# A change to a kernel

A Trainium2 kernel in raw Bass. Each change is traced through the code before it is run; then its result is given, and at the end why.

## The inputs

From the reference program:

~~~python
D_MODEL = 1024
BATCH = 1
SEQ = 1024
DEPTH = 2
GRID_W = 64
CTX_LEN = 256
N_MIXERS = 2
WIDTH = D_MODEL
NA_HEADS = 16
NA_HEAD_DIM = WIDTH // NA_HEADS
NA_WIN_R = 8
NA_WIN_C = 16
DIFF_HEADS = 8
DIFF_HEAD_DIM = WIDTH // (2 * DIFF_HEADS)
Q_BLOCK = 128
ROPE_BASE = 10000.0
LN_EPS = 1e-5
DEEPNORM_ALPHA = (2.0 * DEPTH) ** 0.25
DEEPNORM_BETA = (8.0 * DEPTH) ** -0.25
N_NA_LAYERS = (DEPTH + 1) // 2
N_DIFF_LAYERS = DEPTH // 2
kernel_name = 'hybrid_natten_diffattn_dit'
_drawn_inputs = setup_inputs
def setup_inputs(seed: int = 0) -> dict:
    key = jax.random.key(seed)
    ks = jax.random.split(key, 13)
    f32 = jnp.float32
    x = jax.random.normal(ks[0], (BATCH, SEQ, D_MODEL), f32)
    c = jax.random.normal(ks[1], (BATCH, D_MODEL), f32)
    ctx = jax.random.normal(ks[2], (BATCH, CTX_LEN, D_MODEL), f32)
    c_ctx = jax.random.normal(ks[3], (D_MODEL,), f32)
    w_mod = jax.random.normal(ks[4], (DEPTH, D_MODEL, 3 * D_MODEL), f32) * (0.5 * D_MODEL ** -0.5)
    b_mod = 0.02 * jax.random.normal(ks[5], (DEPTH, 3 * D_MODEL), f32)
    w_in = jax.random.normal(ks[6], (DEPTH, D_MODEL, 4 * WIDTH), f32) * (D_MODEL ** -0.5)
    w_out = jax.random.normal(ks[7], (DEPTH, WIDTH, D_MODEL), f32) * (WIDTH ** -0.5 * DEEPNORM_BETA)
    ln_g = 1.0 + 0.02 * jax.random.normal(ks[8], (DEPTH, D_MODEL), f32)
    ln_b = 0.02 * jax.random.normal(ks[9], (DEPTH, D_MODEL), f32)
    na_rpb = 0.1 * jax.random.normal(ks[10], (N_NA_LAYERS, NA_HEADS, 2 * NA_WIN_R - 1, 2 * NA_WIN_C - 1), f32)
    diff_lambda = 0.1 * jax.random.normal(ks[11], (N_DIFF_LAYERS, 4, DIFF_HEAD_DIM), f32)
    diff_subln_g = 1.0 + 0.02 * jax.random.normal(ks[12], (N_DIFF_LAYERS, 2 * DIFF_HEAD_DIM), f32)
    return {'x': x, 'c': c, 'ctx': ctx, 'c_ctx': c_ctx, 'w_mod': w_mod, 'b_mod': b_mod,
            'w_in': w_in, 'w_out': w_out, 'ln_g': ln_g, 'ln_b': ln_b, 'na_rpb': na_rpb,
            'diff_lambda': diff_lambda, 'diff_subln_g': diff_subln_g}
def setup_inputs(seed=0):
    import zlib
    import numpy as np
    out = dict(_drawn_inputs(seed))
    spreads = {}
    factors = {'b_mod': 4.179, 'na_rpb': 22.377, 'diff_lambda': 4.286, 'diff_subln_g': 31.224}
    for name, (base, spread) in spreads.items():
        noise = np.random.default_rng([zlib.crc32(name.encode()), seed]).standard_normal(out[name].shape)
        drawn = base * np.exp(spread * noise) if base else spread * noise
        out[name] = jnp.asarray(drawn.astype(out[name].dtype))
    for name, factor in factors.items():
        out[name] = (out[name] * factor).astype(out[name].dtype)
    return out
~~~

## The kernel

This version passes the check below. Parts that the changes do not touch are left out, as marked.

~~~python
import math
from contextlib import ExitStack
import concourse.bass as bass
import numpy as np
from concourse import mybir
P = 128
D = 1024
SEQ = 1024
CTX = 256
TOK = SEQ + CTX
KT = D // P
NCH = D // P
LAT_TILES, CTX_TILES = SEQ // P, CTX // P
TOK_TILES = LAT_TILES + CTX_TILES
# ... lines 15 to 24 left out
CELL = BAND * STRIP
BANDS, STRIPS = ROWS // BAND, GRID_W // STRIP
# ... lines 27 to 34 left out
INNER, EDGE = 0, 1
# ... lines 36 to 45 left out
GROUPS = [(0, 512), (512, 512), (1024, 256)]
BLOCKS = [2 * D, D, 0, 3 * D]
SWAP16 = [i ^ 16 for i in range(32)]
CREDIT = 1
AHEAD = 4
ROW_PAD = P
def f(ap):
    return ap.bitcast(F32)
class Memory:
    def __init__(self, nc, stack):
# ... lines 56 to 62 left out
        self.q_stack = sb("q_stack", [P, 2, TOK], F32R)
# ... lines 64 to 77 left out
        self.psum = stack.enter_context(nc.psum_tensor("acc", [P, 8, 512], F32))
    def bank(self, b, width=512):
# ... lines 80 to 82 left out
class TokenRows:
    def __init__(self, nc, stack, l, kept):
        sb = lambda n, shape: stack.enter_context(nc.sbuf_tensor(f"{n}{l}", shape, F32))
        own = sb("token_rows", [P, TOK_TILES - len(kept), D])
        self.rows = [own[:, i, :] for i in range(TOK_TILES - len(kept))] + kept
        tmp = sb("token_tmp", [P, 2, 512])
        self.tmp = [tmp[:, i, :] for i in range(2)]
class OutputRows:
    def __init__(self, nc, stack, l, conds):
        sb = lambda n, shape: stack.enter_context(nc.sbuf_tensor(f"{n}{l}", shape, F32))
# ... lines 93 to 96 left out
        self.cols = sb("cols_in", [P, P])
class NearMemory:
# ... lines 99 to 101 left out
    def place(self, nc, stack):
        sb = lambda n, shape, dt=F32: stack.enter_context(nc.sbuf_tensor("near_" + n, shape, dt))
# ... lines 104 to 111 left out
class FarMemory:
    def __init__(self, nc, stack):
        sb = lambda n, shape, dt=F32: stack.enter_context(nc.sbuf_tensor("far_" + n, shape, dt))
# ... lines 115 to 122 left out
def modulation(nc, m, stack, near, first_rows, w_mod, cond_in, b_cols_in, lam_in, sub_in, ident_in, biases, load_tile, load_weights):
# ... lines 124 to 131 left out
    row_ready, turned, cols_done = sem("row"), sem("turned"), sem("cols")
# ... lines 133 to 137 left out
    with nc.Block() as block:
# ... lines 139 to 170 left out
        def _(v):
# ... lines 172 to 186 left out
            nc.vector.tensor_tensor(sums[:, 0:1], sums[:, 3:4], sums[:, 2:3], ALU.subtract).then_inc(dve, 1)
# ... lines 188 to 195 left out
            cols = m.bank(6, 64).rearrange("p (k c) -> p c k", c=2)
            for cnd in range(2):
                nc.vector.tensor_tensor(m.mod_cols[:, 0, cnd, :], cols[:, cnd, 0:2 * KT], m.b_cols[:, 0, :], ALU.add)\
# ... lines 199 to 203 left out
        def _(pe):
            pe.wait_ge(cond_ready, 1)
            for n in range(PIECES):
                k, j = n // 2, n % 2
                pe.wait_ge(w_in[n % NS], 16 * (n // NS + 1))
                for half in range(2):
                    mm = nc.tensor.matmul(m.psum[0:2, 2 * j + half, :], m.cond_act[:, :, k],
                                          slots[n % NS][:, half * 512:(half + 1) * 512],
# ... lines 212 to 218 left out
class Bias:
# ... lines 220 to 223 left out
    def expand(self, engine):
        for rows in range(2):
            for r in range(BAND):
                src = self.by_column[rows, :, :, :, BAND - 1 - r:BAND - 1 - r + K_ROWS, :]
                dst = self.by_query[rows, r * STRIP:(r + 1) * STRIP]
                engine.dma_start(dst.rearrange("c s h n -> c (s h) n"), src.rearrange("c s h d j -> c (s h) (d j)"))\
# ... lines 230 to 232 left out
def bias_parts():
    parts = [[] for kind in range(KINDS)]
    for b in range(ROW_BLOCKS):
        for half in range(2):
            band = b * 2 + half
            first, last = max(band - 1, 0), min(band + 1, BANDS - 1)
            rows = EDGE if band in (0, BANDS - 1) else INNER
            for s in range(2):
                for kind in range(KINDS):
                    strip = s + 2 * (0, 1, COL_BLOCKS - 1)[kind]
                    low, high = max(strip - 1, 0), min(strip + 1, STRIPS - 1)
                    cols = EDGE if strip in (0, STRIPS - 1) else INNER
                    at = kind * K_STRIPS + low - K_STRIP0[(0, 1, COL_BLOCKS - 1)[kind]]
                    parts[kind].append((half * 64 + s * CELL, b, at, high - low + 1, first - K_BAND0[b], last - first + 1,
                                        rows, cols * NEAR + low - strip + 1, first - band + 1))
    return parts
class LateModulation:
# ... lines 250 to 254 left out
        self.acc = [near.late_acc[:, i, :] for i in range(2)]
# ... lines 256 to 284 left out
    def take_row(self, act, c, bank):
        act.wait_ge(self.row_stored, CREDIT + c * 16)
        act.wait_ge(self.reduced, CREDIT + c * 1 + 1)
        self.nc.scalar.activation(self.row, self.m.psum[0:2, bank, :], ACT.Copy, scale=0.5).then_inc(self.row_ready, 1)
# ... lines 289 to 293 left out
class Tokens:
    def __init__(self, nc, m, stack, l, rows):
# ... lines 296 to 298 left out
        self.turned, self.modulated, self.hi_done, self.lo_done = sem("turned"), sem("modulated"), sem("hi"), sem("lo")
# ... lines 300 to 307 left out
    def modulate(self, act, g, k):
        n, w, cnd = g * KT + k, GROUPS[g][1], g // 2
        cols = self.m.mod_cols[:, self.l, cnd, :]
# ... lines 311 to 313 left out
        self.nc.scalar.activation(self.tmp[n % 2][:, 0:w], self.m.bank(TOKEN_BANKS[self.l][n % 4], w), ACT.Identity,
                                  scale=cols[:, KT + k:KT + k + 1], bias=cols[:, k:k + 1]).then_inc(self.modulated, 1)
    def split(self, v, g, k):
        n, (t0, w) = g * KT + k, GROUPS[g]
        hi, tmp = self.m.h_hi[:, k, t0:t0 + w], self.tmp[n % 2][:, 0:w]
        v.wait_ge(self.modulated, n + 1)
        self.nc.vector.tensor_copy(hi, tmp).then_inc(self.hi_done, 1)
        v.wait_ge(self.hi_done, n + 1)
        self.nc.vector.tensor_tensor(self.m.h_lo[:, k, t0:t0 + w], tmp, f(hi), ALU.subtract).then_inc(self.lo_done, 1)
# ... lines 323 to 328 left out
class Projection:
    def __init__(self, nc, m, stack, l, w_in):
# ... lines 331 to 335 left out
        self.evac, self.tanh_done, self.gate_done = sem("evac"), sem("tanh"), sem("gate_done")
        self.v_turned, self.v_ready, self.k_ready = sem("v_turned"), sem("v_ready"), sem("k_ready")
        lat_only = l == DEPTH - 1
        self.q_groups = 2 if lat_only else 3
        sizes = [3, 3, self.q_groups, self.q_groups]
        self.cum = [sum(sizes[:b + 1]) for b in range(4)]
        self.G = self.cum[-1]
        self.groups = [(b, g) for b in range(4) for g in range(sizes[b])]
        self.gate_groups = list(range(self.cum[2], self.G))
# ... lines 345 to 359 left out
    def split_hi_part(self, act, c, b):
        act.wait_ge(self.w_loaded[b % 2], CREDIT + c * 32 + 16 * (b // 2 + 1))
        if b >= 2:
            act.wait_ge(self.proj, CREDIT + c * self.G + ([0] + self.cum)[b - 1])
        self.nc.scalar.activation(self.m.w_hi[:, b % 2, :, :], self.m.w_raw[:, b % 2, :, :], ACT.Copy)\
            .then_inc(self.w_hi, 1)
    def split_lo_part(self, v, c, b):
        v.wait_ge(self.w_hi, CREDIT + c * 4 + (b + 1))
        self.nc.vector.tensor_tensor(self.m.w_lo[:, b % 2, :, :], self.m.w_raw[:, b % 2, :, :],
                                     f(self.m.w_hi[:, b % 2, :, :]), ALU.subtract).then_inc(self.w_split, 1)
    def product(self, pe, c, j):
        self.product_part(pe, c, j, 0, KT)
    def product_part(self, pe, c, j, first, last):
        nc, m = self.nc, self.m
        b, g = self.groups[j]
        t0, w = GROUPS[g]
# ... lines 376 to 379 left out
        for k in range(first, last):
            for i, (wt, ht) in enumerate(((m.w_hi, m.h_hi), (m.w_hi, m.h_lo), (m.w_lo, m.h_hi))):
                mm = nc.tensor.matmul(m.bank(self.bank_of(j), w), wt[:, b % 2, k, :], ht[:, k, t0:t0 + w],
# ... lines 383 to 385 left out
    def turn_v(self, pe, c, n):
        pe.wait_ge(self.evac, CREDIT + c * self.evacs + (self.v_turns[n][0] + 1))
        if n >= 2:
            pe.wait_ge(self.v_ready, CREDIT + c * self.v_parts * self.NV + self.v_parts * (n - 1))
        for i, t0 in enumerate(self.v_turns[n][1]):
            mm = self.nc.tensor.transpose(self.m.psum[:, 4 + n % 2, i * P:(i + 1) * P], self.m.k_raw[:, t0:t0 + P],
                                          self.m.ident[:, :])
        mm.then_inc(self.v_turned, 1)
    def evacuate(self, act, c, j):
        b, g = self.groups[j]
        t0, w = GROUPS[g]
        dst = (self.m.k_raw, self.m.k_raw, self.m.y)[b]
        act.wait_ge(self.proj, CREDIT + c * self.G + (j + 1))
        if b == 1:
            act.wait_ge(self.v_turned, CREDIT + c * self.NV + self.turned_by[g])
        self.nc.scalar.activation(dst[:, t0:t0 + w], self.m.bank(self.bank_of(j), w), ACT.Copy,
                                  scale=SCALE if b == 2 else 1.0).then_inc(self.evac, 1)
    def duplicate_k(self, act, c, h):
        act.wait_ge(self.k_own, CREDIT + c * self.k_owns[0] + self.k_owns[1])
        own, other = slice(64 * h, 64 * h + 64), slice(64 - 64 * h, 128 - 64 * h)
        self.nc.scalar.activation(self.m.k_dup[other, h, :, :], f(self.m.k_dup[own, h, :, :]), ACT.Copy)\
            .then_inc(self.k_ready, 1)
    def gate_tanh(self, act, c, j):
        t0, w = GROUPS[self.groups[j][1]]
        act.wait_ge(self.proj, CREDIT + c * self.G + (j + 1))
        self.nc.scalar.activation(self.m.gate[:, t0:t0 + w], self.m.bank(self.bank_of(j), w), ACT.Tanh, scale=0.5)\
            .then_inc(self.tanh_done, 1)
    def gate_silu(self, v, c, j):
        g = self.groups[j][1]
        t0, w = GROUPS[g]
        v.wait_ge(self.tanh_done, CREDIT + c * self.q_groups + (g + 1))
        self.nc.vector.scalar_tensor_tensor(self.m.gate[:, t0:t0 + w], self.m.gate[:, t0:t0 + w], 1.0,
                                            self.m.bank(self.bank_of(j), w), ALU.add, ALU.mult)\
            .then_inc(self.gate_done, 1)
class NearProjection(Projection):
    def __init__(self, nc, m, near, stack, w_in):
# ... lines 422 to 427 left out
        self.evacs, self.v_parts = 3, 2
        self.splits = 2 * (self.cum[2] - 3)
        self.k_own, self.k_owns = self.x_lo, (self.splits, 6)
    def bank_of(self, j):
        if j < 3:
            return 7
        return (j - 3) % 4 if j < self.cum[2] else (6, 7, 7)[j - self.cum[2]]
    def bank_free(self, pe, c, j):
        if j == 0:
            pe.wait_ge(self.gate_done, CREDIT + c * self.q_groups)
        elif j < 3:
            pe.wait_ge(self.evac, CREDIT + c * self.evacs + j)
        elif 7 <= j < self.cum[2]:
# ... lines 441 to 446 left out
    def values_hi(self, act, c, n):
        act.wait_ge(self.v_turned, CREDIT + c * self.NV + (n + 1))
        for h in range(2):
            src, hi, lo = self.turned_values(n, h)
            self.nc.scalar.activation(hi, src, ACT.Copy, scale=0.5).then_inc(self.v_hi, 1)
    def values_lo(self, v, c, n):
        for h in range(2):
            v.wait_ge(self.v_hi, CREDIT + c * 2 * self.NV + (2 * n + 2))
            src, hi, lo = self.turned_values(n, h)
            self.nc.vector.scalar_tensor_tensor(lo, src, 0.5, f(hi), ALU.mult, ALU.subtract).then_inc(self.v_ready, 1)
    def split_views(self, j, h):
        m, (b, g) = self.m, self.groups[j]
        t0, w = GROUPS[g]
        own, other = slice(64 * h, 64 * h + 64), slice(64 - 64 * h, 128 - 64 * h)
        src = m.psum[own, self.bank_of(j), 0:w]
        if b == 1:
            return src, m.k_dup[own, h, 0, t0:t0 + w], m.k_dup[own, h, 1, t0:t0 + w]
        hi, lo = m.q_stack[own, h, t0:t0 + w], m.q_stack[other, h, t0:t0 + w]
        if g < ROW_BLOCKS:
            src = src.rearrange("p (r b n) -> p r b n", r=2, n=2 * CELL)
            hi, lo = (t.rearrange("p (b r n) -> p r b n", r=2, n=2 * CELL) for t in (hi, lo))
        return src, hi, lo
    def split_x_hi(self, act, c, j):
        act.wait_ge(self.proj, CREDIT + c * self.G + (j + 1))
        for h in range(2):
            src, hi, lo = self.split_views(j, h)
            self.nc.scalar.activation(hi, src, ACT.Copy, scale=SCALE if self.groups[j][0] == 1 else 1.0).then_inc(self.x_hi, 1)
    def split_x_lo(self, v, c, j):
        for h in range(2):
            src, hi, lo = self.split_views(j, h)
            v.wait_ge(self.x_hi, CREDIT + c * self.splits + (2 * (j - 3) + h + 1))
            if self.groups[j][0] == 1:
                ins = self.nc.vector.scalar_tensor_tensor(lo, src, SCALE, f(hi), ALU.mult, ALU.subtract)
            else:
                ins = self.nc.vector.tensor_tensor(lo, src, f(hi), ALU.subtract)
            ins.then_inc(self.x_lo, 1)
    def pe_part(self, pe, c, ring_free, gate_bank_free):
# ... lines 484 to 491 left out
        for j in range(6, self.cum[2]):
            self.product(pe, c, j)
        gate_bank_free(pe)
        self.product(pe, c, self.cum[2])
        pe.wait_ge(self.x_lo, CREDIT + (c + 1) * self.splits)
        pe.wait_ge(self.k_ready, CREDIT + c * 2 + 2)
    def act_part(self, act, c, gate_free, last):
# ... lines 499 to 516 left out
        self.gate_tanh(act, c, self.cum[2])
    def dve_part(self, v, c, last, late):
        self.split_lo_part(v, c, 2)
        self.values_lo(v, c, 0)
        self.values_lo(v, c, 1)
        self.split_x_lo(v, c, 3)
        self.values_lo(v, c, 2)
        self.values_lo(v, c, 3)
        self.split_x_lo(v, c, 4)
        late.sum(v, c, 0)
        self.values_lo(v, c, 4)
        self.split_x_lo(v, c, 5)
        self.split_lo_part(v, c, 3)
        late.sum(v, c, 1)
        for j in range(6, self.cum[2]):
            self.split_x_lo(v, c, j)
            late.sum(v, c, j - 4)
        if not last:
            self.split_lo_part(v, c, 4)
        self.gate_silu(v, c, self.cum[2])
class FarProjection(Projection):
    def __init__(self, nc, m, far, stack, w_in):
        super().__init__(nc, m, stack, 1, w_in)
        self.far = far
        self.k_own, self.q_ready, self.k_hi, self.q_hi = (self.sem(n) for n in ("k_own", "q_ready", "k_hi", "q_hi"))
        self.rot_shuffled, self.rot_scaled, self.dve = (self.sem("rot_" + n) for n in ("shuffled", "scaled", "dve"))
        self.v_turns = [(g, range(t0, t0 + w, P)) for g, (t0, w) in enumerate(GROUPS)]
        self.NV = len(self.v_turns)
        self.turned_by = [1, 2, 3]
        self.evacs, self.v_parts, self.k_owns = self.cum[2], 1, (2, 2)
    def bank_of(self, j):
        return (2, 0, 1, 3)[j % 4] if j < self.cum[2] else 8 - self.G + j
    def bank_free(self, pe, c, j):
        if AHEAD <= j < self.cum[2]:
            pe.wait_ge(self.evac, CREDIT + c * self.cum[2] + (j - 3))
    def evacuate_v(self, act, c, n):
        act.wait_ge(self.v_turned, CREDIT + c * self.NV + (n + 1))
        count = len(self.v_turns[n][1])
        t0 = self.v_turns[n][1][0] // P
        dst = self.far.v[:, t0:t0 + count, :].rearrange("p t n -> p (t n)")
        self.nc.scalar.activation(dst, self.m.bank(4 + n % 2, count * P), ACT.Copy).then_inc(self.v_ready, 1)
    def pe_part(self, pe, c, gate_bank_free):
        self.turn_v(pe, c, 0)
        self.turn_v(pe, c, 1)
        self.product(pe, c, AHEAD)
        self.turn_v(pe, c, 2)
        for j in range(AHEAD + 1, self.cum[2]):
# ... lines 564 to 571 stand in the diff
        self.evacuate(act, c, 3)
        self.evacuate_v(act, c, 1)
        self.evacuate_v(act, c, 2)
        self.evacuate(act, c, 4)
# ... lines 576 to 585 stand in the diff
        self.gate_tanh(act, c, self.cum[2])
    def rotate(self, v, c, x, block, g):
        a, n = GROUPS[g]
        turn = 2 * block + g
        cols = slice(a, a + n)
        scratch = self.far.prob[:, :, :].rearrange("p b n -> p (b n)")
        rot, scaled = scratch[:, cols], scratch[:, SEQ + a:SEQ + a + n]
        self.nc.vector.tensor_tensor(scaled, x[:, cols], self.far.rope[:, 0, cols], ALU.mult).then_inc(self.dve, 1)
        self.nc.vector.stream_shuffle(rot, x[:, cols], SWAP16).then_inc(self.rot_shuffled, 1)
        v.wait_ge(self.dve, CREDIT + c * 8 + (2 * turn + 1))
        v.wait_ge(self.rot_scaled, CREDIT + c * 4 + (turn + 1))
        self.nc.vector.tensor_tensor(x[:, cols], scaled, rot, ALU.add).then_inc(self.dve, 1)
        v.wait_ge(self.dve, CREDIT + c * 8 + (2 * turn + 2))
    def scale_partner(self, pool, c):
        for turn in range(4):
            a, n = GROUPS[turn % 2]
            rot = self.far.prob[:, :, :].rearrange("p b n -> p (b n)")[:, a:a + n]
            pool.wait_ge(self.rot_shuffled, CREDIT + c * 4 + (turn + 1))
            self.nc.gpsimd.tensor_tensor(rot, rot, self.far.rope[:, 1, a:a + n], ALU.mult).then_inc(self.rot_scaled, 1)
    def split_k(self, v, c):
        m = self.m
        for g in range(2):
            v.wait_ge(self.evac, CREDIT + c * self.cum[2] + (self.cum[0] + g + 1))
            self.rotate(v, c, m.k_raw, 0, g)
        v.wait_ge(self.evac, CREDIT + c * self.cum[2] + self.cum[1])
        for h in range(2):
            own = slice(64 * h, 64 * h + 64)
            self.nc.vector.tensor_copy(m.k_dup[own, h, 0, :], m.k_raw[own, :]).then_inc(self.k_hi, 1)
        for h in range(2):
            own = slice(64 * h, 64 * h + 64)
# ... lines 616 to 643 stand in the diff
        sem = lambda n: stack.enter_context(nc.semaphore(f"w{l}_" + n))
        self.loaded = [sem("loaded0"), sem("loaded1")]
        self.hi, self.ready = sem("hi"), sem("ready")
        self.stage = [m.w_raw[:, s, :, :].rearrange("p k n -> p (k n)") for s in range(2)]
    def load(self, sp, p, k):
        if k == 0:
            sp.wait_ge(p.w_split, CREDIT + 4 * NCH)
        if k >= 2:
            sp.wait_ge(self.ready, k - 1)
        sp.dma_start(self.stage[k % 2], self.w_out[self.l, k * P:(k + 1) * P, :]).then_inc(self.loaded[k % 2], 16)
    def split_hi(self, act, p, k):
        if k == 0:
            act.wait_ge(p.proj, CREDIT + NCH * p.G)
        act.wait_ge(self.loaded[k % 2], 16 * (k // 2 + 1))
        self.nc.scalar.activation(self.m.h_hi[:, k, 0:D], self.stage[k % 2], ACT.Copy).then_inc(self.hi, 1)
    def copy_hi(self, pool, p, k):
        if k == 0:
            pool.wait_ge(p.proj, CREDIT + NCH * p.G)
        pool.wait_ge(self.loaded[k % 2], 16 * (k // 2 + 1))
        self.nc.gpsimd.tensor_copy(self.m.h_hi[:, k, 0:D], self.stage[k % 2]).then_inc(self.hi, 1)
    def split_lo(self, pool, k):
        pool.wait_ge(self.hi, k + 1)
        self.nc.gpsimd.tensor_tensor(self.m.h_lo[:, k, 0:D], self.stage[k % 2], f(self.m.h_hi[:, k, 0:D]),
                                     ALU.subtract).then_inc(self.ready, 1)
def each_chunk(engine, chunk):
    with engine.Fori(0, NCH - 1) as c:
        chunk(c, False)
    chunk(NCH - 1, True)
class Unit:
# ... lines 673 to 690 left out
    def rows(self):
        return slice(64 * self.head, 64 * self.head + 64)
    def other_rows(self):
        return slice(64 - 64 * self.head, 128 - 64 * self.head)
# ... lines 695 to 705 left out
def neighbourhood(nc, m, near, stack, p, tokens, x_in, out_w, after, biases, w_mod, mod_rows, y_out):
# ... lines 707 to 746 left out
    for step in range(2):
        for half in range(2):
            k = 4 * step + 2 * half
            fill[2 + step, half] = (1, 0, k, k + 2)
            fill[4 + step, half] = (1, 1, k, k + 2)
            fill[6 + step, half] = (1, 2, k, k + 2)
            fill[8 + step, half] = (1, 3, k, k + 2)
    filled = {step: piece[0:2] for (step, half), piece in fill.items() if piece[3] == KT}
# ... lines 755 to 784 left out
    def run():
        with nc.Block() as block:
            @block.sync
            def _(sp):
# ... lines 789 to 832 left out
                sp.wait_ge(late.row_stored, CREDIT + 16 * NCH)
                sp.wait_ge(y_stored, CREDIT + 16 * (NCH - 1))
            @block.gpsimd
            def _(pool):
                pool.wait_ge(y_stored, CREDIT + 16 * (NCH - 1))
                pool.wait_ge(p.v_turned, CREDIT + NCH * p.NV)
                after.load_y(pool, 0)
                pool.wait_ge(p.proj, CREDIT + (NCH - 1) * p.G + p.cum[2])
# ... lines 841 to 843 left out
                pool.wait_ge(p.proj, CREDIT + NCH * p.G)
# ... lines 845 to 850 left out
                pool.wait_ge(y_ready, CREDIT + (NCH - 1) * COLS + 2)
                after.split_own(pool, 0)
                pool.wait_ge(s_done, CREDIT + NCH * NI)
                for i in range(2, 4):
                    after.split_head(pool, i)
                pool.wait_ge(y_ready, CREDIT + (NCH - 1) * COLS + 4)
# ... lines 857 to 859 left out
            def _(act):
# ... lines 861 to 865 left out
                p.evacuate(act, 0, 0)
                for k in range(KT):
                    tokens.modulate(act, 2, k)
                p.evacuate(act, 0, 1)
                p.split_hi_part(act, 0, 1)
                p.evacuate(act, 0, 2)
                act.wait_ge(holes_set, 4)
                def chunk(c, last):
                    def take_filled(step):
                        if step in filled:
# ... lines 876 to 878 left out
                            elif j < 3 and not last:
                                p.evacuate(act, c + 1, j)
# ... lines 881 to 884 left out
                    def take_hi(n):
                        act.wait_ge(turned, CREDIT + c * NT + (n + 1))
                        act.wait_ge(av_done, CREDIT + c * NT + slot_free[n])
                        nc.scalar.activation(turned_part(near.pt_hi, n), turned_bank(n), ACT.Copy).then_inc(pt_hi, 1)
                    def repeat_factors(col):
# ... lines 890 to 892 left out
                        nc.scalar.activation(near.factors.rearrange("p (r h n) -> p r h n", r=2, h=2), repeated(4), ACT.Copy)\
                            .then_inc(factors_ready, 1)
                    def take_low(col):
# ... lines 896 to 898 left out
                        for u in units[2 * col:2 * col + 2]:
                            nc.scalar.activation(u.of_queries(m.y[u.rows(), :]), result(u, u.other_rows()), ACT.Copy).then_inc(y_low, 1)
# ... lines 901 to 927 left out
            def _(v):
                for k in range(KT):
                    tokens.split(v, 0, k)
                p.split_lo_part(v, 0, 0)
# ... lines 932 to 934 left out
                p.split_lo_part(v, 0, 1)
# ... lines 936 to 938 left out
                def chunk(c, last):
# ... lines 940 to 957 left out
                    def take_lo(n):
                        v.wait_ge(pt_hi, CREDIT + c * NT + (n + 1))
                        nc.vector.tensor_tensor(turned_part(near.pt_lo, n), turned_bank(n), f(turned_part(near.pt_hi, n)),
                                                ALU.subtract).then_inc(pt_ready, 1)
# ... lines 962 to 970 left out
                    p.dve_part(v, c, last, late)
                    for step in range(NU + 1):
# ... lines 973 to 994 left out
                        if step in filled and not filled[step][0]:
                            p.gate_silu(v, c, filled[step][1])
                        if step == 4 and not last:
                            p.split_lo_part(v, c, 5)
# ... lines 999 to 1004 left out
            def _(pe):
# ... lines 1006 to 1017 left out
                def chunk(c, last):
                    def scores(s):
# ... lines 1020 to 1022 left out
                        for row, i in enumerate(u.items):
                            for part in range(2):
                                lhs, k = u.queries(m.q_stack[:, u.head, :], row), m.k_dup[:, u.head, part, :]
                                if u.local:
                                    nc.tensor.matmul(local_scores(i), lhs, u.keys(k, row), start=(part == 0), stop=(part == 1))
                            for part in range(2):
                                lhs, k = u.queries(m.q_stack[:, u.head, :], row), m.k_dup[:, u.head, part, :]
# ... lines 1030 to 1054 left out
                    def values(n):
                        s, j, slot, first, tiles, blocks = batches[n]
                        u = units[s]
                        if n == 0:
                            pe.wait_ge(p.gate_done, CREDIT + c * p.q_groups + 1)
# ... lines 1060 to 1070 left out
                    def fill_in(step, half):
                        if last and (step, half) in fill_last:
                            k0, k1 = fill_last[step, half]
                            if k0 == 0:
                                pe.wait_ge(p.gate_done, CREDIT + c * p.q_groups + 3)
                            after.part(pe, 0, 1, k0, k1)
                        if (step, half) not in fill:
                            return
                        next_chunk, j, k0, k1 = fill[step, half]
# ... lines 1080 to 1083 left out
                        if j == z2 and k0 == 0:
                            pe.wait_ge(p.gate_done, CREDIT + c * p.q_groups + 2)
# ... lines 1086 to 1088 left out
                    for step in range(NU + 1):
# ... lines 1090 to 1101 left out
                        if step == NU:
                            if not last:
                                pe.wait_ge(p.evac, CREDIT + (c + 1) * p.evacs + 3)
# ... lines 1105 to 1117 left out
def differential(nc, m, far, stack, p, tokens, before, out_w, after, rope_in, y_out):
# ... lines 1119 to 1129 left out
    NQ = LAT_TILES
    KEYS = TOK_TILES
    turns = [(t, a, min(4, KEYS - a)) for t in range(NQ) for a in range(0, KEYS, 4)]
# ... lines 1133 to 1135 left out
    prob = lambda mp, t: bufs[t % 3] if mp == 0 else bufs[3 + t % 2]
# ... lines 1137 to 1139 left out
    variances, roots, inv_rms = (m.stats[:, 40 + i * NQ:40 + (i + 1) * NQ] for i in range(3))
    def run():
        with nc.Block() as block:
            @block.sync
            def _(sp):
# ... lines 1145 to 1154 left out
                    else:
                        for k in range(KT):
                            out_w.load(sp, p, k)
                    if not last:
                        sp.wait_ge(y_ready, CREDIT + c * 2 + 2)
                        sp.dma_start(y_out[bass.ds(c * P, P), 0:SEQ], m.y[:, 0:SEQ]).then_inc(y_stored, 16)
                each_chunk(sp, chunk)
                sp.wait_ge(y_stored, CREDIT + 16 * (NCH - 1))
            @block.gpsimd
            def _(pool):
# ... lines 1165 to 1171 stand in the diff
                pool.wait_ge(p.proj, CREDIT + (NCH - 1) * p.G + p.cum[2])
                after.split_head(pool, 0)
                pool.wait_ge(after.y_ready, after.ready(0))
                after.load_y(pool, 1)
                for k in range(KT):
                    out_w.copy_hi(pool, p, k)
                    out_w.split_lo(pool, k)
                    if k == 0:
                        after.split_head(pool, 1)
                    if k >= KT - 2:
                        pool.wait_ge(out_w.ready, k + 1)
                        after.load_y(pool, k - (KT - 2) + 2)
                pool.wait_ge(s_done, CREDIT + NCH * 2 * NQ)
                for i in range(2, 4):
                    after.split_head(pool, i)
                pool.wait_ge(y_ready, CREDIT + (NCH - 1) * 2 + 1)
# ... lines 1188 to 1190 left out
            def _(act):
# ... lines 1192 to 1202 left out
                p.evacuate(act, 0, 0)
                for k in range(KT):
                    tokens.modulate(act, 2, k)
                p.evacuate(act, 0, 1)
                act.wait_ge(before.mm_done, TOK_TILES)
                p.split_hi_part(act, 0, 1)
                p.evacuate(act, 0, 2)
                before.act_end(act)
                def chunk(c, last):
                    def exp(mp, t):
                        act.wait_ge(max_done, CREDIT + c * 2 * NQ + (2 * t + mp + 1))
                        nc.scalar.activation(prob(mp, t), m.banks(3 * mp, 0, TOK), ACT.Exp,
                                             bias=stat(t, mp), accum_out=stat(t, 2 + mp)).then_inc(exp_done, 1)
                    def evac(n):
                        w = turns[n][2] * P
                        act.wait_ge(turned, CREDIT + c * NT + (n + 1))
                        act.wait_ge(av_done, CREDIT + c * NT + max(n - 3, 0))
                        nc.scalar.activation(far.pt[:, n % 4, 0:w], m.bank(6, w), ACT.Copy).then_inc(pt_ready, 1)
                    def take_y(half):
# ... lines 1222 to 1227 stand in the diff
                               last)
                    exp(0, 0)
                    exp(1, 0)
                    p.gate_tanh(act, c, p.G - 1)
                    exp(0, 1)
                    evac(0)
                    exp(1, 1)
                    for t in range(NQ):
                        if t == 4:
                            take_y(0)
                        evac(TPT * t + 1)
                        if t + 2 < NQ:
                            exp(0, t + 2)
                        evac(TPT * t + 2)
                        if t + 1 < NQ:
# ... lines 1243 to 1251 stand in the diff
                    act.wait_ge(var_done, CREDIT + c * 1 + 1)
                    nc.scalar.activation(roots, variances, ACT.Sqrt).then_inc(root_done, 1)
                each_chunk(act, chunk)
            @block.vector
            def _(v):
                before.dve_start(v)
                for i in range(TOK_TILES - 1):
                    before.dve_tile(v, i)
                v.wait_ge(before.mm_done, TOK_TILES)
                for k in range(KT):
                    tokens.split(v, 0, k)
                p.split_lo_part(v, 0, 0)
# ... lines 1264 to 1267 left out
                p.split_lo_part(v, 0, 1)
                v.wait_ge(rope_loaded, 16)
                def chunk(c, last):
                    def row_max(mp, t):
                        v.wait_ge(s_done, CREDIT + c * 2 * NQ + (2 * t + mp + 1))
                        nc.vector.reduce_max(stat(t, mp), m.banks(3 * mp, 0, TOK), AX, negate=True).then_inc(max_done, 1)
                    def combine(t):
                        v.wait_ge(exp_done, CREDIT + c * 2 * NQ + (2 * t + 2))
                        nc.vector.reciprocal(stat(t, 4), stat(t, 3)).then_inc(coef, 1)
                        nc.vector.tensor_scalar(eps_col(t), stat(t, 2), stat(t, 2), EPS, ALU.mult, ALU.mult).then_inc(coef, 1)
                        v.wait_ge(coef, CREDIT + c * 3 * NQ + (3 * t + 2))
                        nc.vector.tensor_scalar(stat(t, 5), stat(t, 2), stat(t, 4), m.neg_lambda[:, :], ALU.mult, ALU.mult)\
                            .then_inc(coef, 1)
                        v.wait_ge(coef, CREDIT + c * 3 * NQ + (3 * t + 3))
                        e0, e1 = prob(0, t), prob(1, t)
                        nc.vector.scalar_tensor_tensor(e0, e1, stat(t, 5), e0, ALU.mult, ALU.add).then_inc(p_ready, 1)
                    def root_mean_square():
                        v.wait_ge(ms_done, CREDIT + c * NQ + NQ)
                        nc.vector.tensor_tensor(variances, m.bank(6, NQ), m.stats[:, 32:32 + NQ], ALU.add).then_inc(var_done, 1)
                        v.wait_ge(root_done, CREDIT + c * 1 + 1)
                        nc.vector.reciprocal(inv_rms, roots).then_inc(inv_done, 1)
                        v.wait_ge(inv_done, CREDIT + c * 1 + 1)
                        for t in range(NQ):
                            nc.vector.tensor_scalar(sq[:, t * P:(t + 1) * P], m.ident[:, :], inv_rms[:, t:t + 1], float(P),
                                                    ALU.mult, ALU.mult).then_inc(diag_ready, 1)
                    def finish(half):
                        cols = slice(half * 512, half * 512 + 512)
                        v.wait_ge(spread, CREDIT + c * 2 + (half + 1))
                        nc.vector.scalar_tensor_tensor(y_sb[:, cols], y_sb[:, cols], m.sub_gain[:, :], m.bank(6 + half),
# ... lines 1297 to 1305 stand in the diff
                            row_max(0, t + 1)
                        if t == 0:
                            p.gate_silu(v, c, p.G - 1)
                        if t:
# ... lines 1310 to 1317 stand in the diff
                each_chunk(v, chunk)
            @block.tensor
            def _(pe):
                before.pe_part(pe)
                pe.wait_ge(before.normed, 4)
                pe.wait_ge(before.psum_free, TOK_TILES - 1)
                for k in range(KT):
                    tokens.turn(pe, 0, k)
                for g in range(2):
                    if g == 1:
                        pe.wait_ge(before.psum_free, TOK_TILES)
                    for k in range(KT):
                        if k == 0:
                            pe.wait_ge(before.normed, (8, TOK_TILES)[g])
                        tokens.turn(pe, g + 1, k)
                        pe.wait_ge(tokens.lo_done, g * KT + k + 1)
                        p.product_part(pe, 0, g, k, k + 1)
                pe.wait_ge(tokens.lo_done, 3 * KT)
                p.product(pe, 0, 2)
                p.product(pe, 0, 3)
                def chunk(c, last):
# ... lines 1339 to 1344 stand in the diff
                                                      m.k_dup[:, mp, part, k0:k0 + w], start=(part == 0), stop=(part == 1))
                        mm.then_inc(s_done, 1)
                    def turn(n):
                        t, a, cnt = turns[n]
                        pe.wait_ge(p_ready, CREDIT + c * NQ + (t + 1))
                        pe.wait_ge(pt_ready, CREDIT + c * NT + n)
                        for i in range(cnt):
                            mm = nc.tensor.transpose(m.psum[:, 6, i * P:(i + 1) * P],
                                                     prob(0, t)[:, (a + i) * P:(a + i + 1) * P], m.ident[:, :])
                        mm.then_inc(turned, 1)
                    def values(n):
                        t, a, cnt = turns[n]
                        if n == 0:
                            pe.wait_ge(p.gate_done, CREDIT + c * p.q_groups + p.q_groups)
# ... lines 1359 to 1366 left out
                    def ahead(j):
                        pe.wait_ge(exp_done, CREDIT + c * 2 * NQ + (2 * NQ - 1 if j < 3 else 2 * NQ))
# ... lines 1369 to 1380 left out
                    pe.wait_ge(p.gate_done, CREDIT + c * p.q_groups + 1)
                    for t in range(NQ):
                        turn(TPT * t)
                        if t + 2 < NQ:
                            scores(0, t + 2)
                        else:
                            ahead(t + 2 - NQ)
# ... lines 1388 to 1390 left out
                        if t + 2 < NQ:
# ... lines 1392 to 1398 left out
                    for t in range(NQ):
# ... lines 1400 to 1402 left out
                    for half in range(2):
                        pe.wait_ge(diag_ready, CREDIT + c * NQ + 4 * (half + 1))
                        nc.tensor.matmul(m.bank(6 + half), m.mean_mat[:, :], sq[:, half * 512:half * 512 + 512],
# ... lines 1406 to 1414 left out
class Project:
    def __init__(self, nc, m, stack, l, own, t_buf, out_w, y_in, gate_of, mod_rows, b_gate, ln_g, ln_b, rows, out_rows, tiles):
# ... lines 1417 to 1426 left out
        self.hi, self.lo = ([slots[i % 4][part] for i in range(tiles)] for part in range(2))
# ... lines 1428 to 1434 left out
        self.gain, self.g_row, self.beta_row, self.b_row, self.x_buf = own.gain, own.g_row, own.beta_row, own.b_row, own.x_buf
        self.cols, self.t_buf = own.cols, [t_buf[i % len(t_buf)] for i in range(tiles)]
# ... lines 1437 to 1442 left out
    def bank_of(self, i, half):
        return 7 if self.l == 0 and (i, half) == (0, 1) else 2 * (i % 3) + half
# ... lines 1445 to 1447 left out
    def split_head(self, pool, i):
        hi, lo = self.hi[i][:, 0:KT - 1, :], self.lo[i][:, 0:KT - 1, :]
# ... lines 1450 to 1452 left out
        self.nc.gpsimd.tensor_copy(hi, self.raw[i]).then_inc(self.y_hi, 1)
        pool.wait_ge(self.y_hi, self.ready(i))
        self.nc.gpsimd.tensor_tensor(lo, self.raw[i], f(hi), ALU.subtract).then_inc(self.y_ready, 1)
    def split_own(self, pool, i):
        hi, lo, y = self.hi[i][:, KT - 1, :], self.lo[i][:, KT - 1, :], self.m.y[:, i * P:(i + 1) * P]
        self.nc.gpsimd.tensor_copy(hi, y).then_inc(self.y_hi, 1)
        pool.wait_ge(self.y_hi, self.ready(i, 1))
        self.nc.gpsimd.tensor_tensor(lo, y, f(hi), ALU.subtract).then_inc(self.y_ready, 1)
    def part(self, pe, i, half, first, last):
# ... lines 1462 to 1464 left out
        for k in range(first, last):
# ... lines 1466 to 1468 left out
            for n, (yt, wt) in enumerate(((self.hi[i], m.h_hi), (self.hi[i], m.h_lo), (self.lo[i], m.h_hi))):
                mm = self.nc.tensor.matmul(m.bank(self.bank_of(i, half)), yt[:, k, :], wt[:, k, half * 512:half * 512 + 512],
                                           start=(k == 0 and n == 0), stop=(k == KT - 1 and n == 2))
        return mm
    def sync_part(self, sp):
# ... lines 1474 to 1479 left out
        for i in range(self.tiles):
# ... lines 1481 to 1483 left out
            if i == 1 and self.l == 0:
                for cnd in range(2):
                    sp.dma_start(self.cols[2 * KT * cnd:2 * KT * (cnd + 1), :],
                                 mod_rows[cnd, ROW_PAD + D:ROW_PAD + 3 * D].rearrange("(k p) -> k p", p=P)).then_inc(self.cols_in, 16)
    def pool_part(self, pool):
        for i in range(4, self.tiles):
            if i < 6:
                pool.wait_ge(self.y_ready, self.ready(i - 2))
                self.load_y(pool, i)
        for i in range(4, self.tiles):
            self.split_head(pool, i)
            self.split_own(pool, i)
            if i + 2 < self.tiles:
                pool.wait_ge(self.y_ready, self.ready(i))
                self.load_y(pool, i + 2)
# ... lines 1499 to 1512 left out
    def take_cols(self, v):
        nc, m = self.nc, self.m
        v.wait_ge(self.cols_turned, 1)
        for cnd in range(2):
            cols = m.mod_cols[:, 1, cnd, :]
            nc.vector.tensor_tensor(cols, m.psum[:, 6, 2 * KT * cnd:2 * KT * (cnd + 1)], m.b_cols[:, 1, :], ALU.add)\
                .then_inc(self.cols_done, 1)
            v.wait_ge(self.cols_done, 2 * cnd + 1)
            nc.vector.tensor_scalar(cols[:, KT:], cols[:, KT:], 1.0, None, ALU.add).then_inc(self.cols_done, 1)
    def dve_tile(self, v, i):
# ... lines 1523 to 1546 left out
        nc.vector.tensor_scalar(t, t, stat(i, 12, 13), stat(i, 16, 17), ALU.subtract, ALU.mult).then_inc(self.dve, 1)
# ... lines 1548 to 1553 left out
    def pe_part(self, pe):
        nc, m = self.nc, self.m
        for i in range(2, self.tiles):
            pe.wait_ge(self.y_ready, self.ready(i))
            if i >= 3:
                pe.wait_ge(self.psum_free, i - 2)
            for k in range(KT):
                if k == KT - 1:
                    pe.wait_ge(self.y_ready, self.ready(i, 1))
                for n, (yt, wt) in enumerate(((self.hi[i], m.h_hi), (self.hi[i], m.h_lo), (self.lo[i], m.h_hi))):
                    for half in range(2):
# ... lines 1565 to 1571 stand in the diff
    def run(self):
        with self.nc.Block() as block:
            @block.sync
            def _(sp):
                self.sync_part(sp)
            @block.gpsimd
            def _(pool):
                self.pool_part(pool)
            @block.scalar
            def _(act):
# ... lines 1582 to 1646 left out
def bias_kinds(rpb):
    inside = [(0, 0), (WIN_R - 1 - WIN_R // 2, RPB_H - WIN_R - (WIN_R - 1 - WIN_R // 2)),
              (WIN_C - 1 - WIN_C // 2, RPB_W - WIN_C - (WIN_C - 1 - WIN_C // 2))]
    inner = lambda t, axis: np.pad(t[tuple(slice(lo, t.shape[i] - hi) if i == axis else slice(None) for i, (lo, hi) in enumerate(inside))],
# ... lines 1651 to 1677 left out
~~~

## The check

Each version is built for the chip and then run in the instruction-level simulator with its race detector on. The run must end, and the outputs must be finite and agree with the reference within bounds. A version can fail by a data race, a semaphore race, a deadlock, NaN or inf, wrong values, a read of memory that it has not written, or a refusal by the build. The simulator fills memory that was never written with NaN and refuses most reads of bytes that still belong to an earlier tile.

## Change 1, to the kernel above

~~~diff
--- before.py
+++ after.py
@@ -564,8 +564,6 @@
             self.product(pe, c, j)
         gate_bank_free(pe)
         self.product(pe, c, self.cum[2])
-        pe.wait_ge(self.q_ready, CREDIT + (c + 1) * 2 * self.q_groups)
-        pe.wait_ge(self.k_ready, CREDIT + c * 2 + 2)
     def act_part(self, act, c, gate_free, y_free, last):
         self.split_hi_part(act, c, 2)
         self.evacuate_v(act, c, 0)
@@ -576,10 +574,10 @@
         self.evacuate(act, c, 5)
         self.split_hi_part(act, c, 3)
         y_free(act)
-        for j in range(6, self.cum[2]):
-            self.evacuate(act, c, j)
+        self.evacuate(act, c, 6)
         self.duplicate_k(act, c, 0)
         self.duplicate_k(act, c, 1)
+        self.evacuate(act, c, 7)
         if not last:
             self.split_hi_part(act, c, 4)
         gate_free(act)
@@ -616,28 +614,30 @@
             v.wait_ge(self.k_hi, CREDIT + c * 2 + (h + 1))
             self.nc.vector.tensor_tensor(m.k_dup[own, h, 1, :], m.k_raw[own, :], f(m.k_dup[own, h, 0, :]), ALU.subtract)\
                 .then_inc(self.k_own, 1)
-    def split_q(self, v, c):
+    def split_q(self, engine, ops, c, g):
         m, n = self.m, self.q_groups
-        for g in range(n):
-            t0, w = GROUPS[g]
-            v.wait_ge(self.evac, CREDIT + c * self.cum[2] + (self.cum[1] + g + 1))
-            self.rotate(v, c, m.y, 1, g)
-            for h in range(2):
-                own = slice(64 * h, 64 * h + 64)
-                self.nc.vector.tensor_copy(m.q_stack[own, h, t0:t0 + w], m.y[own, t0:t0 + w]).then_inc(self.q_hi, 1)
-            for h in range(2):
-                own, other = slice(64 * h, 64 * h + 64), slice(64 - 64 * h, 128 - 64 * h)
-                v.wait_ge(self.q_hi, CREDIT + c * 2 * n + (2 * g + h + 1))
-                self.nc.vector.tensor_tensor(m.q_stack[other, h, t0:t0 + w], m.y[own, t0:t0 + w],
-                                             f(m.q_stack[own, h, t0:t0 + w]), ALU.subtract).then_inc(self.q_ready, 1)
-    def dve_part(self, v, c, last):
+        t0, w = GROUPS[g]
+        for h in range(2):
+            own = slice(64 * h, 64 * h + 64)
+            ops.tensor_copy(m.q_stack[own, h, t0:t0 + w], m.y[own, t0:t0 + w]).then_inc(self.q_hi, 1)
+        for h in range(2):
+            own, other = slice(64 * h, 64 * h + 64), slice(64 - 64 * h, 128 - 64 * h)
+            engine.wait_ge(self.q_hi, CREDIT + c * 2 * n + (2 * g + h + 1))
+            ops.tensor_tensor(m.q_stack[other, h, t0:t0 + w], m.y[own, t0:t0 + w],
+                              f(m.q_stack[own, h, t0:t0 + w]), ALU.subtract).then_inc(self.q_ready, 1)
+    def pool_part(self, pool, c):
+        self.scale_partner(pool, c)
+        pool.wait_ge(self.dve, CREDIT + c * 8 + 8)
+        self.split_q(pool, self.nc.gpsimd, c, 1)
+    def dve_part(self, v, c):
         self.split_lo_part(v, c, 2)
         self.split_k(v, c)
         self.split_lo_part(v, c, 3)
-        self.split_q(v, c)
-        if not last:
-            self.split_lo_part(v, c, 4)
-        self.gate_silu(v, c, self.cum[2])
+        for g in range(2):
+            v.wait_ge(self.evac, CREDIT + c * self.cum[2] + (self.cum[1] + g + 1))
+            self.rotate(v, c, self.m.y, 1, g)
+            if g == 0:
+                self.split_q(v, self.nc.vector, c, 0)
 class OutWeights:
     def __init__(self, nc, m, stack, l, w_out):
         self.nc, self.m, self.l, self.w_out = nc, m, l, w_out
@@ -1165,7 +1165,7 @@
                 before.pool_part(pool)
                 pool.wait_ge(rope_loaded, 16)
                 with pool.Fori(0, NCH) as c:
-                    p.scale_partner(pool, c)
+                    p.pool_part(pool, c)
                 pool.wait_ge(y_stored, CREDIT + 16 * (NCH - 1))
                 pool.wait_ge(p.k_own, CREDIT + NCH * p.k_owns[0])
                 after.load_y(pool, 0)
@@ -1222,6 +1222,8 @@
                         cols = slice(half * 512, half * 512 + 512)
                         act.wait_ge(av_done, CREDIT + c * NT + 4 * TPT * (half + 1))
                         nc.scalar.activation(y_sb[:, cols], m.bank(7), ACT.Copy).then_inc(y_raw, 1)
+                    def square(half):
+                        cols = slice(half * 512, half * 512 + 512)
                         act.wait_ge(y_raw, CREDIT + c * 2 + (half + 1))
                         nc.scalar.activation(sq[:, cols], y_sb[:, cols], ACT.Square).then_inc(sq_done, 1)
                     p.act_part(act, c, lambda e: e.wait_ge(y_ready, CREDIT + c * 2), lambda e: e.wait_ge(y_stored, CREDIT + c * 16),
@@ -1243,9 +1245,12 @@
                             evac(TPT * t + 3)
                         if t + 2 < NQ:
                             exp(1, t + 2)
-                        if t == 3 and not last:
+                        if t == 5:
+                            square(0)
+                        if t == NQ - 2 and not last:
                             p.split_hi_part(act, c, 5)
                     take_y(1)
+                    square(1)
                     if not last:
                         for j in range(3):
                             p.evacuate(act, c + 1, j)
@@ -1297,9 +1302,12 @@
                                                        ALU.mult, ALU.mult).then_inc(fin, 1)
                         v.wait_ge(fin, CREDIT + c * 2 + (half + 1))
                         nc.vector.tensor_tensor(m.y[:, cols], y_sb[:, cols], m.gate[:, cols], ALU.mult).then_inc(y_ready, 1)
-                    p.dve_part(v, c, last)
+                    p.dve_part(v, c)
                     row_max(0, 0)
                     row_max(1, 0)
+                    p.gate_silu(v, c, p.cum[2])
+                    if not last:
+                        p.split_lo_part(v, c, 4)
                     combine(0)
                     for t in range(NQ):
                         if t + 1 < NQ:
@@ -1310,8 +1318,8 @@
                             combine(t)
                         if t + 1 < NQ:
                             row_max(1, t + 1)
-                        if t == 4 and not last:
-                            p.split_lo_part(v, c, 5)
+                    if not last:
+                        p.split_lo_part(v, c, 5)
                     root_mean_square()
                     finish(0)
                     finish(1)
@@ -1339,6 +1347,10 @@
                     def scores(mp, t):
                         if t:
                             pe.wait_ge(exp_done, CREDIT + c * 2 * NQ + (2 * (t - 1) + mp + 1))
+                        else:
+                            pe.wait_ge(p.k_ready, CREDIT + c * 2 + mp + 1)
+                        if mp == 0 and t in (0, 4):
+                            pe.wait_ge(p.q_ready, CREDIT + c * 4 + (2 if t == 0 else 4))
                         for g, (k0, w) in enumerate(GROUPS):
                             for part in range(2):
                                 mm = nc.tensor.matmul(m.bank(3 * mp + g, w), m.q_stack[:, mp, t * P:(t + 1) * P],
@@ -1565,7 +1577,7 @@
                         mm = nc.tensor.matmul(m.bank(self.bank_of(i, half)), yt[:, k, :], wt[:, k, half * 512:half * 512 + 512],
                                               start=(k == 0 and n == 0), stop=(k == KT - 1 and n == 2))
             mm.then_inc(self.mm_done, 1)
-            if self.l == 0 and i == 2:
+            if self.l == 0 and i == 3:
                 pe.wait_ge(self.cols_in, 32)
                 nc.tensor.transpose(m.psum[:, 6, 0:4 * KT], self.cols[0:4 * KT, :], m.ident[0:4 * KT, 0:4 * KT])\
                     .then_inc(self.cols_turned, 1)
~~~

### Trace

1. Hunks in order.
- `FarProjection.pe_part`: the closing waits on `q_ready` (all of the chunk) and `k_ready` (both) go.
- `act_part`: `evacuate(6)`, `duplicate_k(0)`, `duplicate_k(1)`, then `evacuate(7)`; both evacuations came first before.
- `split_q` takes an engine and one group; group 1 moves to Pool. Touches `m.y`, `q_stack`, `q_hi`, `q_ready`, `dve`.
- `dve_part`: loses `gate_silu` and `split_lo_part(4)`.
- Pool `Fori` calls `pool_part`.
- `take_y` is cut into `take_y` and `square`; `square(0)` runs at t=5, `split_hi_part(5)` at t=6.
- DVE: `gate_silu(8)` and `split_lo_part(4)` follow `row_max(1, 0)`; `split_lo_part(5)` follows the t loop.
- `scores` gains waits on `k_ready` and `q_ready`.
- `Project.pe_part`: the transpose into bank 6 moves from i=2 to i=3.

2. Constants for l=1: `q_groups` = 2, sizes [3,3,2,2], `cum` = [3,6,8,10], G = 10. Projection banks `(2, 0, 1, 3)[j % 4]`: j=4 bank 2, j=5 bank 0, j=6 bank 1, j=7 bank 3. j=8 has bank 8-10+8 = 6, j=9 bank 7. Scores use `m.bank(3 * mp + g, w)`: mp 0 banks 0,1,2; mp 1 banks 3,4,5.

3. `q_ready` counts. Each group gives two, so four per chunk. DVE gives the first two, Pool the other two. Can Pool's pair satisfy the wait for `c*4 + 2` first? Pool waits `self.dve >= CREDIT + c * 8 + 8`, the add of turn 3, which DVE issues after `split_q(v, ..., 0)`. The Trainium skill (TensorE page) calls the VectorE queue strict FIFO and (VectorE page) says DRAIN delays the next op until the pipe empties. The add also waits for `rot_scaled` `c*4 + 4`, a round trip through Pool. The printed code has no direct wait on DVE's `q_ready`, so this rests on DVE order; it is a small risk and not a clear fault.

4. `q_hi`. In chunk c, DVE waits for 4c+1 and 4c+2 before `rotate(..., 1)`, so both of its increments are in before Pool's. Pool waits 4c+3 and 4c+4. Next chunk: DVE's copies follow its `row_max` waits on `s_done` for t≥4, behind PE's `q_ready` 4c+4, behind Pool's subtracts. Closed.

5. Does Pool read finished `m.y[:, 512:1024]`? The add of turn 3 is `dve` increment 8. Pool waits for it. The later overwrite in `finish(1)` follows scores of t=4 and later, so it is ordered. Pool writes `q_stack` columns 512:1024, while scores t=0..3 read 0:512. Disjoint. The t=4 wait is `c*4 + 4`, all four increments. Closed.

6. Is the Pool operand form legal? Both inputs of the subtract start on partition 64h, the output on the other half; the operands are in SBUF, none in PSUM. The hi bytes were written by Pool itself and `engine.wait_ge(self.q_hi, ...)` stands between, as the Trainium skill (GPSIMD page) demands where another core's partitions are read. It states no rule against an output on other partitions. F32R outputs on Pool occur already in `split_own`.

7. Rotation scratch. `rot` is `prob` columns 0:1024 flat, `scaled` 1024:2048, and each row buffer is 1280 wide if it comes from there. Could `exp(0, 0)` overwrite it while group 1 rotates, now that scores(0,0) starts after group 0? `exp(0,0)` waits `max_done`, whose `row_max(0, 0)` comes after `dve_part`, and `rotate` ends with `v.wait_ge(self.dve, ... 2 * turn + 2)`. Ordered.

8. ACT and DVE cycles. `duplicate_k` waits `k_own` c*2+2; `split_k` needs `evac` through c*8+6 only, so `evacuate(7)` being behind is no cycle. DVE needs `evac` c*8+8 for g=1; ACT supplies it after the duplicates. `row_max(1, 0)` precedes `gate_silu(8)`; the PE wait `gate_done c*2+1` stands directly ahead of the t loop. The calls of scores(0,0) and scores(1,0) lie in left-out lines, presumably ahead of it. No cycle shows.

9. What did the removed waits order besides data? Bank reuse. Old: `q_ready` at `(c + 1) * 4` meant DVE had passed `evac >= c*8 + 8`, so ACT had finished reading j=4..7, banks 2,0,1,3, before any score matmul.
New, scores(0,0), banks 0,1,2: `k_ready` c*2+1 comes from `duplicate_k(0)`, behind `evacuate(6)`; `q_ready` c*4+2 comes after `v.wait_ge(self.evac, ... cum[1] + 0 + 1)` = c*8+7. Those banks held j=5,6,4, all evacuated. Closed.

10. New, scores(1,0), banks 3,4,5. The waits are `k_ready >= CREDIT + c*2 + 2` and, because `mp == 0` is false, none on `q_ready`. Bank 3 holds j=7, read by `evacuate(act, c, 7)`. Is that read ordered before the write? `k_ready` c*2+2 is the completion of `duplicate_k(1)`, which ACT issues before `evacuate(7)`. The earlier `q_ready` c*4+2 implies only `evac` c*8+7, which is `evacuate(6)`. DVE waits for c*8+8 only at g=1, whose results PE first awaits at t=4. Product 8 waits on weights from `split_lo_part(3)`, whose hi part ACT made before `evacuate(6)`.
Chunk 0: `evac` reaches CREDIT+7 with j=6; PE may start `matmul(m.bank(3, 512), ..., start=True)` with `evac` still CREDIT+7 and the ACT copy of bank 3 into `m.y[:, 512:1024]` in flight or not begun. Nothing printed orders them. The same holds in every chunk.

11. Could a left-out line close it? Lines 1369-1380 hold the calls and possibly product 9 with its bank-7 wait. PE's bank 7 concerns `take_y` and `finish`, not j=7. `bank_free` for j≥8 waits nothing. In time the read probably ends first, because DVE still does `split_lo_part(3)`, a rotation and a split before `q_ready` c*4+2. That is timing, and a race detector judges ordering. The Trainium skill (PSUM page) says a TensorE write and a ScalarE read on one bank and quadrant at once is a collision.

12. Remaining places. `square(0)` waits `y_raw` c*2+1; its `sq_done` readers in the left-out lines have the count unchanged. `split_hi_part(5)` waits proj c*10+10, product 9, issued long before t=6. `split_lo_part(5)` waits only for `w_hi`, with no dependence on PE's ahead product of j=3. The moved transpose uses bank 6; the place of `take_cols` in DVE order is left out, and of DVE PE at i=3 needs only `psum_free` 1.

13. Weighing: the bank 3 pair, ACT read of j=7 against the PE write of scores(1,0), lost its printed order in every chunk. The split `q_ready` between two engines is a lesser, semaphore-kind doubt. Values would likely be right in simulated time. The forecast is a data race on PSUM bank 3.

Verdict before the run: it fails with a data race (chance of passing: 17 in 100).

### Result

The version failed with a data race.

~~~text
PsumBankConflict: PSUM bank conflict (core 0): PE WRITE(acc) and the earlier Activation READ(acc) both use PSUM bank 3, partitions 0-31, and nothing orders them: the earlier instruction is Activation instruction #871 and engine PE is only synchronized with Activation instructions through #870.
Prior Instruction I-4634 : ACT Activation wait:S[p1_proj]>=R[Activation_tmp_4631] out=[dt.float32@y_set+512:[[1280, 128], [1, 512]]] in=[dt.float32@acc_set+1536:[[4096, 128], [1, 512]], 0, 0.125, 0] func=ActivationFunctionType.Copy  update:S[p1_evac]++1
Current Instruction I-6600 :  PE Matmult wait:S[p1_k_ready]>=R[PE_tmp_6597] out=[dt.float32@acc_set+1536:[[4096, 128], [1, 512]]] in=[dt.float32r@k_dup_set+2560:[[5120, 128], [1, 512]], dt.float32r@q_stack_set+1280:[[2560, 128], [1, 128]]] start_tensor_calc=True stop_tensor_calc=False tile_size=(128, 128) tile_position=(0, 0) 
~~~

## Trying a fix

Step 10 found this. Activation #871 in the message is `evacuate(act, c, 7)` (offset 1536, bank 3); the `Matmult` is `scores(1, 0)` waiting on `p1_k_ready`, ordered through #870, `duplicate_k` of head 1. PE needs a direct wait for `evac` 8, which keeps the new ACT order.

~~~diff
--- before.py
+++ after.py
@@ -1350,4 +1350,6 @@
                         else:
                             pe.wait_ge(p.k_ready, CREDIT + c * 2 + mp + 1)
+                            if mp == 1:
+                                pe.wait_ge(p.evac, CREDIT + c * p.cum[2] + p.cum[2])
                         if mp == 0 and t in (0, 4):
                             pe.wait_ge(p.q_ready, CREDIT + c * 4 + (2 if t == 0 else 4))
~~~

Evacuation 7 gives the eighth `evac` increment of its chunk, so the count c*8+8 orders the bank 3 read before `scores(1, 0)`. ACT reaches it without any score, so no cycle is seen; the next chunk's increments come later on ACT. The two-engine counts of `q_ready` and `q_hi` look ordered through `dve`. The main risk is a fault hidden by the first, there or at the moved transpose, whose partner `take_cols` is called in left-out lines. Chance of passing: 80 in 100.

The patched version failed with a data race.

~~~text
RaceCondition: Serialization hazard (Pool instruction with Q7 core 0 reading SBUF partitions 64-79 then Pool instruction with Q7 core 4 reading SBUF partitions 64-79): the earlier instruction is Pool instruction #130 and engine Pool is only synchronized with Pool instructions through #128 when the current instruction issues; two Q7 cores both reading, or both writing, the same 16 SBUF partitions at the same time can corrupt data and hang the Pool engine (seen on trn2 hardware). Make the Pool engine wait for the earlier instruction's completion before it issues the current one.
Earlier instruction:
I-4362 :  PL TensorTensor wait:S[p1_q_hi]>=R[Pool_tmp_4359] out=[dt.float32r@q_stack_set+1792:[[2560, 64], [1, 512]]] in=[dt.float32@y_set+82432:[[1280, 64], [1, 512]], dt.float32@q_stack_set+165632:[[2560, 64], [1, 512]]] op=AluOpType.subtract  update:S[p1_q_ready]++1
Current instruction:
[cut]
~~~

### A second try, on top of the first

The bank 3 fault is gone; the run shows a second one that it hid. In the earlier instruction, `y_set+82432` is 64*1280+512, so it is `split_q`'s subtract for h=1, group 1, and Q7 core 0 reads partitions 64-79. Four 128-partition multiplies, two copies and two subtracts per chunk make #128 the h=1 copy, which the `q_hi` wait covers, and #130 the last subtract. The current instruction is cut. In the next chunk `rot_shuffled` follows DVE's `row_max`, PE's scores and `q_ready`, so the likely one is `after.split_head(pool, 0)` behind the loop: core 4 reads 64-79 there, and its printed waits, `proj` 7*10+8 among them, cover no subtract of the last chunk. Moving `split_q` to Pool set it off. Pool must await all four `q_ready` increments; the end of `pool_part` covers every chunk and the exit.

~~~diff
--- before.py
+++ after.py
@@ -630,4 +630,5 @@
         pool.wait_ge(self.dve, CREDIT + c * 8 + 8)
         self.split_q(pool, self.nc.gpsimd, c, 1)
+        pool.wait_ge(self.q_ready, CREDIT + (c + 1) * 2 * self.q_groups)
     def dve_part(self, v, c):
         self.split_lo_part(v, c, 2)
~~~

The wait counts 4c+4: two subtracts of DVE, already issued before the eighth `dve` increment, and Pool's own two. It therefore ends without help from PE, and completes both subtracts before any 128-partition Pool instruction. DVE's increments of the next chunk follow PE's wait for the same count, so they should not race with it. Within `split_q` the half-partition operands keep the same core numbers. What remains is the moved transpose and hidden conflicts in left-out lines. Chance of passing: 77 in 100.

The patched version passed the check.

The patched version passed, but was not run on a chip. In the run of the first patch the PSUM report is gone after the `evac` wait. Naming `split_head(pool, 0)` as the second instruction is an inference, which also leans on left-out lines of `split_head`. Only Pool's own two subtracts lacked a wait; on the shared semaphore `q_ready` waiting for them takes the count of all four. Both faults are cured. The overlap given up is Pool's last subtracts with the first `split_head`; another place is directly behind the loop.

## Why change 1 failed

For the first fault the deciding rule is on the Trainium skill's PSUM page and in the message: two engines on one bank and quadrant need an order. Before the change, the whole-chunk `q_ready` wait, whose last increments followed DVE's wait for `evac` c\*8+8, gave it, and both evacuations preceded the duplicates. On a chip an overlap would raise `PSUM_COLLISION` and can corrupt the read; nothing printed excludes it (not run).

The second fault falls under another rule, stated by the second message: two Q7 cores must not both read, or both write, the same 16 partitions at the same time. In a Pool compute instruction the cores are counted from the start partition of the operand, so a 64-partition operand that starts at 64 and a 128-partition one give the same partitions to different cores. Before the change Pool's loop ran `scale_partner` alone, on all 128 partitions, so the mapping never changed between its instructions or at the loop's exit.

The trace in hindsight. Step 10 decided the first fault, and it holds; its count CREDIT+7 follows from the code, since the message prints no semaphore value. Step 11's "In time the read probably ends first" is a guess about time, and the step itself sets it apart from ordering. Steps 8 and 11 also lean on left-out lines for where the `scores` calls stand.

Step 3's doubt, `q_ready` fed by DVE and then Pool, was reported by no run; the patched version keeps that pair of producers and passes.

Step 6 checked the form of Pool's operands and the wait between the copy and the subtract. It did not ask which Q7 core serves which partitions when a 128-partition instruction follows a 64-partition one, and the second fault lay there.

To carry over. When a whole-chunk wait on PE is split into finer waits and evacuations are reordered against them, check for each PSUM bank the next matmul reuses that some remaining wait implies completion of that bank's last read, not only that the operands are ready. When half-partition work moves to Pool, check also that its completion is ordered before any Pool instruction in which another Q7 core reads the 16 partitions that it reads, or writes those that it writes, at the exit of the loop as well.
